# Prompt depthwise convolutions accumulated in two reserved PSUM banks, a new job-to-bank table, and the sample convolution moved wholly to GpSimd

A Trainium2 kernel in raw Bass, reviewed for correctness before it was run.

## The reference

~~~python
import math
import jax, jax.numpy as jnp
from jax import lax
import numpy as np
D_MODEL = 1024
BATCH = 1
SEQ = 256
DEPTH = 1
DEC_BATCH = 8
DEC_SEQ = 8
PAST_LEN = 2048
PAGE_SIZE = 128
D_CONF = D_MODEL
CONF_KERNEL = 31
D_SSM = D_MODEL
SSM_HEAD_DIM = 64
SSM_HEADS = D_SSM // SSM_HEAD_DIM
SSM_GROUPS = 2
SSM_HPG = SSM_HEADS // SSM_GROUPS
SSM_STATE = 128
SSM_CONV = 4
SSD_CHUNK = 128
XBC_DIM = D_SSM + 2 * SSM_GROUPS * SSM_STATE
D_MIX = D_CONF + D_SSM
IN_COLS = 2 * D_CONF + D_SSM + XBC_DIM + SSM_HEADS
MOE_GROUPS = 4
EXPERTS_PER_GROUP = 8
N_EXPERTS = MOE_GROUPS * EXPERTS_PER_GROUP
TOP_K_INNER = 2
D_EXPERT = D_MODEL // 2
EPS = 1e-6
kernel_name = 'hymba_conformer_ssd_hmoe_step'
def rmsnorm(x, g):
    xf = x.astype(jnp.float32)
    y = xf * lax.rsqrt(jnp.mean(xf * xf, axis=-1, keepdims=True) + EPS)
    return (y * g.astype(jnp.float32)).astype(x.dtype)
def layernorm(x, g, b):
    xf = x.astype(jnp.float32)
    mu = jnp.mean(xf, axis=-1, keepdims=True)
    xc = xf - mu
    y = xc * lax.rsqrt(jnp.mean(xc * xc, axis=-1, keepdims=True) + EPS)
    return (y * g.astype(jnp.float32) + b.astype(jnp.float32)).astype(x.dtype)
def causal_dwconv(buf, u, w, b):
    full = jnp.concatenate([buf.astype(u.dtype), u], axis=1)
    out = lax.conv_general_dilated(full, w[:, None, :].astype(u.dtype), window_strides=(1,),
                                   padding='VALID', dimension_numbers=('NWC', 'WIO', 'NWC'),
                                   feature_group_count=u.shape[-1])
    new_buf = full[:, full.shape[1] - (w.shape[0] - 1):]
    return out + b.astype(u.dtype), new_buf
def ssd_scan(x, dt, a, b_in, c_in, h0, chunk):
    bt, L = x.shape[0], x.shape[1]
    nc = L // chunk
    f32 = jnp.float32
    def chunked(t):
        return t.astype(f32).reshape((bt, nc, chunk) + t.shape[2:])
    xc, dtc, bc, cc = chunked(x), chunked(dt), chunked(b_in), chunked(c_in)
    acum = jnp.cumsum(dtc * a.astype(f32), axis=2)
    xdt = xc * dtc[..., None]
    causal = jnp.tril(jnp.ones((chunk, chunk), dtype=bool))[None, None, :, :, None, None]
    seg = acum[:, :, :, None] - acum[:, :, None, :]
    decay = jnp.exp(jnp.where(causal, seg, -jnp.inf))
    cb = jnp.einsum('bcign,bcjgn->bcijg', cc, bc)
    y_diag = jnp.einsum('bcijg,bcijgr,bcjgrp->bcigrp', cb, decay, xdt)
    decay_to_end = jnp.exp(acum[:, :, -1:] - acum)
    states = jnp.einsum('bcjgn,bcjgr,bcjgrp->bcgrpn', bc, decay_to_end, xdt)
    chunk_decay = jnp.exp(acum[:, :, -1])
    def step(h, inp):
        s, d = inp
        return d[..., None, None] * h + s, h
    h_last, h_prev = lax.scan(step, h0.astype(f32),
                              (jnp.moveaxis(states, 1, 0), jnp.moveaxis(chunk_decay, 1, 0)))
    h_prev = jnp.moveaxis(h_prev, 0, 1)
    y_off = jnp.einsum('bcign,bcigr,bcgrpn->bcigrp', cc, jnp.exp(acum), h_prev)
    y = (y_diag + y_off).reshape(x.shape)
    return y.astype(x.dtype), h_last.astype(h0.dtype)
def mixer(h, conf_buf, ssm_buf, ssm_h, w_in, conf_dw_w, conf_dw_b, conf_ln_g, conf_ln_b,
          ssm_conv_w, ssm_conv_b, dt_bias, a_log, d_skip, ssm_norm_g, w_out):
    bt, L, _ = h.shape
    proj = jnp.einsum('bld,de->ble', h, w_in.astype(h.dtype))
    i1, i2, i3, i4 = D_CONF, 2 * D_CONF, 2 * D_CONF + D_SSM, 2 * D_CONF + D_SSM + XBC_DIM
    u_a, u_b, z, xbc, dt_raw = proj[..., :i1], proj[..., i1:i2], proj[..., i2:i3], proj[..., i3:i4], proj[..., i4:]
    u = u_a * jax.nn.sigmoid(u_b)
    v, conf_buf_new = causal_dwconv(conf_buf, u, conf_dw_w, conf_dw_b)
    v = jax.nn.silu(layernorm(v, conf_ln_g, conf_ln_b))
    xbc_c, ssm_buf_new = causal_dwconv(ssm_buf, xbc, ssm_conv_w, ssm_conv_b)
    xbc_c = jax.nn.silu(xbc_c)
    xs = xbc_c[..., :D_SSM].reshape(bt, L, SSM_GROUPS, SSM_HPG, SSM_HEAD_DIM)
    bs = xbc_c[..., D_SSM:D_SSM + SSM_GROUPS * SSM_STATE].reshape(bt, L, SSM_GROUPS, SSM_STATE)
    cs = xbc_c[..., D_SSM + SSM_GROUPS * SSM_STATE:].reshape(bt, L, SSM_GROUPS, SSM_STATE)
    dt = jax.nn.softplus(dt_raw.astype(jnp.float32) + dt_bias.astype(jnp.float32))
    dt = dt.reshape(bt, L, SSM_GROUPS, SSM_HPG)
    a = -jnp.exp(a_log.astype(jnp.float32)).reshape(SSM_GROUPS, SSM_HPG)
    h0 = ssm_h.reshape(bt, SSM_GROUPS, SSM_HPG, SSM_HEAD_DIM, SSM_STATE)
    chunk = math.gcd(L, SSD_CHUNK)
    y, h_new = ssd_scan(xs, dt, a, bs, cs, h0, chunk)
    y = y + d_skip.astype(y.dtype).reshape(SSM_GROUPS, SSM_HPG, 1) * xs
    yz = (y.reshape(bt, L, D_SSM) * jax.nn.silu(z)).reshape(bt, L, SSM_GROUPS, D_SSM // SSM_GROUPS)
    yz = rmsnorm(yz, jnp.ones((D_SSM // SSM_GROUPS,), jnp.float32)).reshape(bt, L, D_SSM)
    y_ssm = yz * ssm_norm_g.astype(yz.dtype)
    out = jnp.einsum('ble,ed->bld', jnp.concatenate([v, y_ssm], axis=-1), w_out.astype(h.dtype))
    h_new = h_new.reshape(bt, SSM_HEADS, SSM_HEAD_DIM, SSM_STATE)
    return out, conf_buf_new, ssm_buf_new, h_new
def hier_moe(h, rg_w, rg_b, re_w, re_b, w_gate, w_up, w_down):
    shp = h.shape
    t = h.reshape(-1, shp[-1])
    tf = t.astype(jnp.float32)
    lg = tf @ rg_w.astype(jnp.float32) + rg_b.astype(jnp.float32)
    pg = jax.nn.softmax(lg, axis=-1)
    grp = jnp.argmax(lg, axis=-1)
    g1 = jnp.take_along_axis(pg, grp[:, None], axis=-1)
    le_all = jnp.einsum('td,gde->tge', tf, re_w.astype(jnp.float32)) + re_b.astype(jnp.float32)
    le = jnp.take_along_axis(le_all, grp[:, None, None], axis=1)[:, 0]
    top_v, top_i = lax.top_k(le, TOP_K_INNER)
    g2 = jax.nn.softmax(top_v, axis=-1)
    eid = grp[:, None] * EXPERTS_PER_GROUP + top_i
    combine = jnp.sum(jax.nn.one_hot(eid, N_EXPERTS, dtype=jnp.float32) * (g1 * g2)[..., None], axis=1)
    combine = combine.astype(t.dtype)
    acc = jnp.zeros_like(t)
    for e in range(N_EXPERTS):
        hid = jax.nn.silu(t @ w_gate[e].astype(t.dtype)) * (t @ w_up[e].astype(t.dtype))
        acc = acc + combine[:, e:e + 1] * (hid @ w_down[e].astype(t.dtype))
    return acc.reshape(shp)
def setup_inputs(seed: int = 0) -> dict:
    key = jax.random.key(seed)
    ks = jax.random.split(key, 32)
    n = jax.random.normal
    f = jnp.float32
    dt0 = jnp.exp(jax.random.uniform(ks[10], (DEPTH, SSM_HEADS), f, math.log(1e-3), math.log(1e-1)))
    return {
        'x_prompt': n(ks[0], (BATCH, SEQ, D_MODEL), f),
        'x_sample': n(ks[1], (DEC_BATCH, DEC_SEQ, D_MODEL), f),
        'state_conf_conv': n(ks[2], (DEPTH, DEC_BATCH, CONF_KERNEL - 1, D_CONF), f),
        'state_ssm_conv': n(ks[3], (DEPTH, DEC_BATCH, SSM_CONV - 1, XBC_DIM), f),
        'state_ssm': 0.5 * n(ks[4], (DEPTH, DEC_BATCH, SSM_HEADS, SSM_HEAD_DIM, SSM_STATE), f),
        'ln_mix': 1.0 + 0.02 * n(ks[5], (DEPTH, D_MODEL), f),
        'w_in': n(ks[6], (DEPTH, D_MODEL, IN_COLS), f) * D_MODEL ** -0.5,
        'conf_dw_w': n(ks[7], (DEPTH, CONF_KERNEL, D_CONF), f) * CONF_KERNEL ** -0.5,
        'conf_dw_b': 0.02 * n(ks[8], (DEPTH, D_CONF), f),
        'conf_ln_g': 1.0 + 0.02 * n(ks[9], (DEPTH, D_CONF), f),
        'conf_ln_b': 0.02 * n(ks[11], (DEPTH, D_CONF), f),
        'ssm_conv_w': n(ks[12], (DEPTH, SSM_CONV, XBC_DIM), f) * SSM_CONV ** -0.5,
        'ssm_conv_b': 0.02 * n(ks[13], (DEPTH, XBC_DIM), f),
        'ssm_dt_bias': dt0 + jnp.log(-jnp.expm1(-dt0)),
        'ssm_a_log': jnp.log(jax.random.uniform(ks[14], (DEPTH, SSM_HEADS), f, 1.0, 16.0)),
        'ssm_d': 1.0 + 0.1 * n(ks[15], (DEPTH, SSM_HEADS), f),
        'ssm_norm_g': 1.0 + 0.02 * n(ks[16], (DEPTH, D_SSM), f),
        'w_out': n(ks[17], (DEPTH, D_MIX, D_MODEL), f) * D_MIX ** -0.5,
        'ln_ffn': 1.0 + 0.02 * n(ks[18], (DEPTH, D_MODEL), f),
        'router_group_w': n(ks[19], (DEPTH, D_MODEL, MOE_GROUPS), f) * D_MODEL ** -0.5,
        'router_group_b': 0.01 * n(ks[20], (DEPTH, MOE_GROUPS), f),
        'router_expert_w': n(ks[21], (DEPTH, MOE_GROUPS, D_MODEL, EXPERTS_PER_GROUP), f) * D_MODEL ** -0.5,
        'router_expert_b': 0.01 * n(ks[22], (DEPTH, MOE_GROUPS, EXPERTS_PER_GROUP), f),
        'expert_w_gate': n(ks[23], (DEPTH, N_EXPERTS, D_MODEL, D_EXPERT), f) * D_MODEL ** -0.5,
        'expert_w_up': n(ks[24], (DEPTH, N_EXPERTS, D_MODEL, D_EXPERT), f) * D_MODEL ** -0.5,
        'expert_w_down': n(ks[25], (DEPTH, N_EXPERTS, D_EXPERT, D_MODEL), f) * D_EXPERT ** -0.5,
        'ln_final': 1.0 + 0.02 * n(ks[26], (D_MODEL,), f),
    }
def reference(x_prompt, x_sample, state_conf_conv, state_ssm_conv, state_ssm,
              ln_mix, w_in, conf_dw_w, conf_dw_b, conf_ln_g, conf_ln_b,
              ssm_conv_w, ssm_conv_b, ssm_dt_bias, ssm_a_log, ssm_d, ssm_norm_g, w_out,
              ln_ffn, router_group_w, router_group_b, router_expert_w, router_expert_b,
              expert_w_gate, expert_w_up, expert_w_down, ln_final):
    bp = x_prompt.shape[0]
    xp, xs = x_prompt, x_sample
    pc, ps, ph, sc, ss, sh = [], [], [], [], [], []
    for l in range(DEPTH):
        lw = (w_in[l], conf_dw_w[l], conf_dw_b[l], conf_ln_g[l], conf_ln_b[l],
              ssm_conv_w[l], ssm_conv_b[l], ssm_dt_bias[l], ssm_a_log[l], ssm_d[l], ssm_norm_g[l], w_out[l])
        mw = (router_group_w[l], router_group_b[l], router_expert_w[l], router_expert_b[l],
              expert_w_gate[l], expert_w_up[l], expert_w_down[l])
        zc = jnp.zeros((bp, CONF_KERNEL - 1, D_CONF), xp.dtype)
        zs = jnp.zeros((bp, SSM_CONV - 1, XBC_DIM), xp.dtype)
        zh = jnp.zeros((bp, SSM_HEADS, SSM_HEAD_DIM, SSM_STATE), state_ssm.dtype)
        mp, c1, c2, c3 = mixer(rmsnorm(xp, ln_mix[l]), zc, zs, zh, *lw)
        xp = xp + mp
        xp = xp + hier_moe(rmsnorm(xp, ln_ffn[l]), *mw)
        msm, d1, d2, d3 = mixer(rmsnorm(xs, ln_mix[l]), state_conf_conv[l], state_ssm_conv[l], state_ssm[l], *lw)
        xs = xs + msm
        xs = xs + hier_moe(rmsnorm(xs, ln_ffn[l]), *mw)
        pc.append(c1); ps.append(c2); ph.append(c3)
        sc.append(d1); ss.append(d2); sh.append(d3)
    y_prompt = rmsnorm(xp, ln_final)
    y_sample = rmsnorm(xs, ln_final)
    return (y_prompt, y_sample, jnp.stack(pc), jnp.stack(ps), jnp.stack(ph),
            jnp.stack(sc), jnp.stack(ss), jnp.stack(sh))
_drawn_inputs = setup_inputs
def setup_inputs(seed=0):
    import zlib
    import numpy as np
    out = dict(_drawn_inputs(seed))
    spreads = {}
    factors = {'conf_ln_g': 12.785,
     'conf_ln_b': 12.994,
     'ssm_norm_g': 9.822,
     'router_group_b': 24.202,
     'router_expert_b': 20.039,
     'ln_final': 7.836,
     'ln_ffn': 5.954}
    for name, (base, spread) in spreads.items():
        noise = np.random.default_rng([zlib.crc32(name.encode()), seed]).standard_normal(out[name].shape)
        drawn = base * np.exp(spread * noise) if base else spread * noise
        out[name] = __import__('jax').numpy.asarray(drawn.astype(out[name].dtype))
    for name, factor in factors.items():
        out[name] = (out[name] * factor).astype(out[name].dtype)
    return out
~~~

## The kernel before

This version passed the check below.

Parts that the change does not touch are left out, as marked.

~~~python
from contextlib import ExitStack
import concourse.bass as bass
from concourse import mybir
ALU = mybir.AluOpType
ACT = mybir.ActivationFunctionType
AX = mybir.AxisListType
F32 = mybir.dt.float32
I32 = mybir.dt.int32
P = 128
D = 1024
KD = D // P
TP = 256
NB, TB = 8, 8
TS = NB * TB
T = TP + TS
TILES = [(0, 128), (128, 128), (256, 64)]
NC = D // P
KW = 31
HIST = KW - 1
SW = 4
SH = SW - 1
H, HD, NS, G = 16, 64, 128, 2
XBC = D + 2 * G * NS
XC_N = XBC // P
C_UA, C_UB, C_Z, C_X, C_DT = 0, D, 2 * D, 3 * D, 3 * D + XBC
SEQ_W = HIST + TB
U_W = HIST + TP + NB * SEQ_W
XSEQ_W = SH + TB
X_W = SH + TP + NB * XSEQ_W
EPS = 1e-6
NE, EG, NG = 32, 8, 4
FE = 512
CAP = 64
MAXPASS = T // CAP
NC_POOL = 6
BIG = 8192.0
R = 6
UNIT = 4096
UNITS = ["ub0", "ua0", "ub1", "ua1", "x0", "x1", "x2", "z0", "z1", "o0", "o1", "o2", "o3"]
N_MIX = len(UNITS)
R_DWB, R_LNG, R_LNB, R_NG, N_PAR = KW, KW + 1, KW + 2, KW + 3, KW + 4
def bank_jobs():
    jobs = [(("xt", r, q), "dve") for r in range(3) for q in range(2)]
    for c in range(NC):
        jobs += [(("in", "b", c), "act")]
        if c == 0:
            jobs += [(("par",), "act"), (("spar",), "act")]
            jobs += [(("cst", h, q), "act") for h in range(2) for q in range(2)]
        jobs += [(("in", "a", c), "act")]
    jobs += [(("in", "dt", 0), "act")]
    for c in range(XC_N):
        jobs += [(("in", "x", c), "act")]
        if c == 0:
            jobs += [(("dtT",), "act")]
        if c == 1:
            jobs += [(("ut", q), "act") for q in range(2)] + [(("us", q), "act") for q in range(2)]
    for c in range(NC):
        jobs += [(("in", "z", c), "act")]
        if c == 1:
            jobs += [(("xtail", q), "act") for q in range(3)] + [(("xs", q), "act") for q in range(3)]
    jobs += [(("mean",), "dve")]
    for r in range(3):
        jobs += [(("xT", r, q), "dve") for q in range(2)] + [(("bT", r), "dve")]
# ... lines 64 to 67 left out
        if r > 0:
            jobs += [(("eb", r, q), "act") for q in range(2 if r < 2 else 1)]
        if r == 1:
            jobs += [(("hpT", q), "act") for q in range(2)]
        if r == 1:
            jobs += [(("yo", q), "dve") for q in range(2)]
        if r < 2:
            jobs += [((kind, r, q), "act" if r == 0 else "dve") for kind in ("yd", "st") for q in range(2)]
    jobs += [(("yds",), "dve")]
    jobs += [(("h0T", 0, q), "act") for q in range(2)]
    for c in range(NC):
        if c + 1 < NC:
            jobs += [(("h0T", c + 1, q), "act") for q in range(2)]
        jobs += [(("sts", c, q), "dve") for q in range(2)]
        jobs += [(("yos", c), "dve")]
    jobs += [(("rms",), "act")]
    jobs += [(("rms1",), "act")]
    jobs += [(("out", r, q), "dve") for r in range(2) for q in range(2)] + [(("outs",), "dve")]
    jobs += [(("h2", r, q), "dve") for r in range(3) for q in range(2)]
    jobs += [(("lg",), "dve"), (("rank",), "dve"), (("slots",), "dve")]
    return jobs
JOBS = bank_jobs()
J = {name: n for n, (name, _) in enumerate(JOBS)}
RANK = {}
for _who in ("act", "dve"):
    for _i, _n in enumerate([n for n, (_, who) in enumerate(JOBS) if who == _who]):
        RANK[_n] = _i
def build(nc, A, O):
    hn_dram = nc.dram_tensor("hn_scratch", (T, D), F32).ap()
    ye_dram = nc.dram_tensor("ye_scratch", (T * 4, D // 2), F32).ap()
    with ExitStack() as ctx:
        def sb(name, shape, dt=F32):
            return ctx.enter_context(nc.sbuf_tensor(name, shape, dt))
        sems = {}
        def S(name):
            if name not in sems:
                sems[name] = ctx.enter_context(nc.semaphore("s_" + name))
            return sems[name]
        bank = [ctx.enter_context(nc.psum_tensor(f"bank{i}", [P, 512], F32)) for i in range(8)]
        ring = sb("ring", [P, R, UNIT])
        xt = sb("xt", [P, 3, D])
        xtf = xt[:, :, :].rearrange("p r d -> p (r d)")
        ra = sb("region_a", [P, NC * U_W + KD * T])
        rb = sb("region_b", [P, XC_N * X_W])
        zz = sb("zz", [P, NC, T])
        vv = sb("vv", [P, NC, T])
        xc = sb("xc", [P, XC_N, T])
        yt = sb("yt", [P, NC, T])
        flat = lambda t: t[:, :, :].rearrange("p c t -> p (c t)")
        zf, vf, xcf, yf = flat(zz), flat(vv), flat(xc), flat(yt)
        ident = sb("ident", [P, P])
        tri = sb("tri", [P, P])
        later = sb("later", [P, P])
        before = sb("before", [P, P])
        trib = sb("trib", [TS, TS])
        laterb = sb("laterb", [TS, TS])
        ones = sb("ones", [P, P])
        bmask = sb("bmask", [TS, NB])
        par = sb("par", [P, NC, N_PAR])
        spar = sb("spar", [P, XC_N, SW + 1])
        lnmix = sb("lnmix", [P, KD])
# ... lines 129 to 131 left out
        dsk = sb("dsk", [P, NC])
        xs = sb("xs", [P, XC_N, TS])
        ssq = sb("ssq", [P, 8])
        rst = sb("rst", [P, 8])
# ... lines 136 to 186 left out
        def moe(n):
            at[0] += n
            assert at[0] <= NC * U_W + KD * T
            return ra[:, at[0] - n:at[0]]
        r3 = lambda t: t.rearrange("p (r n) -> p r n", r=3)
        lg = r3(moe(3 * 36))
        e1, e2, aa, pos = (r3(moe(3 * NE)) for _ in range(4))
# ... lines 194 to 204 left out
        gcur = [moe(1).bitcast(I32) for _ in range(2)]
        scur = [moe(1).bitcast(I32) for _ in range(2)]
        mcount = moe(1).bitcast(I32)
        sel0 = r3(moe(3 * CAP))
        wait_word = moe(6)
        M_SSUM, M_G1, M_M1, M_M2, M_E, M_R, M_W1, M_W2, M_S1, M_S2, M_T = range(11)
        def toks(r):
            return slice(TILES[r][0], TILES[r][0] + TILES[r][1])
        def bc(ap, shape):
            return ap.to_broadcast(shape)
        def wait(eng, sem, value):
            if isinstance(value, int) and value <= 0:
                return
            eng.wait_ge(sem, value)
        def wait_apart(eng, sem, value):
            eng.wait_ge(S("ident"), 1)
            eng.wait_ge(sem, value)
        filled = S("filled")
        free = {"act": S("act_read"), "dve": S("dve_read")}
        def take(pe, *name):
            n = J[name]
            if n >= 8:
                pe.wait_ge(free[JOBS[n - 8][1]], RANK[n - 8] + 1)
            return bank[n % 8]
        def got(eng, *name):
            eng.wait_ge(filled, J[name] + 1)
            return bank[J[name] % 8]
        def read_of(name):
            n = J[name]
            return free[JOBS[n][1]], RANK[n] + 1
        def after_read(eng, *name):
            eng.wait_ge(*read_of(name))
        ring_in = [S(f"ring_in{s}") for s in range(R)]
        def landed(eng, unit):
            n = UNITS.index(unit)
            eng.wait_ge(ring_in[n % R], 16 * (n // R + 1))
            return ring[:, n % R, :]
        slot_pre = [len([n for n in range(N_MIX) if n % R == s]) for s in range(R)]
        u_slot = [(N_MIX + m) % R for m in range(R)]
        ctx.enter_context(nc.allow_non_contiguous_dma(reason="small parameters and state rows"))
        block = ctx.enter_context(nc.Block())
        w_in = A["w_in"][0].rearrange("(p k) c -> p k c", k=KD)
        w_out = A["w_out"][0].rearrange("(c p) n -> p c n", p=P)
        def expert_src(m, e):
            w = [A["expert_w_gate"], A["expert_w_up"], A["expert_w_down"]][m % 3]
            v = w[0, bass.ds(e, 1)].rearrange("e a b -> (e a) b")
            return v.rearrange("(p k) f -> p (k f)", p=P)
        @block.sync
        def _(sp_):
            def load_x(r, sem):
                t0, n = TILES[r]
                src = A["x_prompt"][0, t0:t0 + n, :] if r < 2 else A["x_sample"].rearrange("b t d -> (b t) d")
                sp_.dma_start(xt[0:n, r, :], src).then_inc(sem, 16)
            for r in range(3):
                load_x(r, S(f"x_in{r}"))
            sp_.dma_start(lnmix[:, :], A["ln_mix"].rearrange("a (p k) -> (a p) k", k=KD)).then_inc(S("mix_in"), 16)
            last = {"ub0": ("in", "a", 3), "ua0": ("in", "a", 3), "ub1": ("in", "a", 7), "ua1": ("in", "a", 7),
                    "x0": ("in", "x", 3), "x1": ("in", "x", 7), "x2": ("in", "x", 11),
                    "z0": ("in", "z", 3), "z1": ("in", "z", 7)}
            col = {"ub": C_UB, "ua": C_UA, "x": C_X, "z": C_Z}
            def slot_free(n):
                if n >= R:
# ... lines 267 to 269 left out
                    elif old[0] == "o":
                        sp_.wait_ge(S("wo_used"), int(old[1]) + 1)
                    else:
                        sp_.wait_ge(filled, J[last[old]] + 1)
            for n, unit in enumerate(UNITS):
                slot_free(n)
                kind, i = unit[:-1], int(unit[-1])
                if kind == "o":
                    dst, src = ring[:, n % R, :].rearrange("p (c n) -> p c n", c=4), w_out[:, 4 * i:4 * i + 4, :]
                else:
                    c0 = col[kind] + 512 * i
                    dst, src = ring[:, n % R, :].rearrange("p (k c) -> p k c", k=KD), w_in[:, :, c0:c0 + 512]
                sp_.dma_start(dst, src).then_inc(ring_in[n % R], 16)
                if n == 1:
                    ld = lambda dst, src: sp_.dma_start(dst, src).then_inc(S("par_in"), 16)
                    ld(pst[0:KW, :], A["conf_dw_w"][0])
                    for row, name in ((R_DWB, "conf_dw_b"), (R_LNG, "conf_ln_g"), (R_LNB, "conf_ln_b"),
# ... lines 287 to 319 left out
            def expert_unit(i, m):
                b = m // 3
                sp_.wait_ge(S("gu_done") if m % 3 < 2 else S("dn_done"), 2 * i + b - 1)
                sp_.dma_start(ring[:, u_slot[m], :], expert_src(m, 2 * i + b)).then_inc(ring_in[u_slot[m]], 16)
            with sp_.Fori(1, NE // 2 - 1) as i:
# ... lines 325 to 342 left out
            for r, (t0, n) in enumerate(TILES):
                sp_.wait_ge(S("y_final"), r + 1)
                dst = O["y_prompt"][0, t0:t0 + n, :] if r < 2 else O["y_sample"].rearrange("b t d -> (b t) d")
                sp_.dma_start(dst, xt[0:n, r, :]).then_inc(S("y_out"), 16)
            sp_.wait_ge(S("y_out"), 48)
            sp_.wait_ge(S("hp_out"), 16)
        @block.gpsimd
        def _(pool):
# ... lines 351 to 363 left out
            link(pool.memset(xb[:, :, 0:SH], 0.0))
            sel = lambda o, pat, op, fill, base, cm: pool.affine_select(
                out=o, in_=o, compare_op=op, fill=fill, base=base, pattern=pat, channel_multiplier=cm)
            sel(ident[:, :], [[-1, P]], ALU.not_equal, 1.0, 0, 1).then_inc(S("ident"), 1)
            sel(tri[:, :], [[1, P]], ALU.is_ge, 0.0, 0, -1)
            sel(later[:, :], [[1, P]], ALU.is_ge, 1.0, 0, -1)
            sel(before[:, :], [[-1, P]], ALU.is_ge, 1.0, 0, 1)
            sel(trib[:, :], [[1, TS]], ALU.is_ge, 0.0, 0, -1)
            link(sel(laterb[:, :], [[-1, TS]], ALU.is_gt, 0.0, 0, 1))
            for m in (trib, laterb):
                v = m[:, :].rearrange("p (b i) -> p b i", b=NB)
                link(sel(v, [[-TB, NB], [0, TB]], ALU.is_ge, 0.0, 0, 1))
                link(sel(v, [[TB, NB], [0, TB]], ALU.is_ge, 0.0, TB - 1, -1))
            link(sel(bmask[:, :], [[-TB, NB]], ALU.is_ge, 0.0, 0, 1))
            link(sel(bmask[:, :], [[TB, NB]], ALU.is_ge, 0.0, TB - 1, -1))
            pool.memset(dtk[:, :, :], 0.0).then_inc(S("consts"), 1)
            for c in range(NC):
                b = c % 2
                after_read(pool, "in", "a", c)
                pool.tensor_tensor(u[:, c, HIST:HIST + TP], uac[b][:, 0:TP], sig[b][:, 0:TP], ALU.mult)
                link(pool.tensor_tensor(usc[:, c, :], uac[b][:, TP:T], sig[b][:, TP:T], ALU.mult))
                pool.tensor_copy(u_seq[:, c, :, HIST:], usc[:, c, :].rearrange("p (b t) -> p b t", b=NB))\
                    .then_inc(S("glu"), 1)
            pool.wait_ge(S("glu"), NC)
            pool.wait_ge(*read_of(("cst", 1, 1)))
            w4 = lambda w, k, n: bc(w[:, 0:n, k:k + 1].unsqueeze(3), [P, n, NB, TB])
            acc = vv[:, 0:NC_POOL, TP:T].rearrange("p c (b t) -> p c b t", b=NB)
            tmp4 = tmp[:, 0:NC_POOL * TS].rearrange("p (c b t) -> p c b t", c=NC_POOL, b=NB)
            pool.wait_ge(filled, J[("us", 1)] + 1)
            link(pool.tensor_tensor(acc, u_seq[:, 0:NC_POOL, :, 0:TB], w4(par, 0, NC_POOL), ALU.mult))
            link(pool.tensor_tensor(acc, acc, w4(par, R_DWB, NC_POOL), ALU.add))
            for k in range(1, KW):
                link(pool.tensor_tensor(tmp4, u_seq[:, 0:NC_POOL, :, k:k + TB], w4(par, k, NC_POOL), ALU.mult))
                ins = pool.tensor_tensor(acc, acc, tmp4, ALU.add)
                if k < KW - 1:
                    link(ins)
                else:
                    ins.then_inc(S("conv_s"), 1)
            pool.wait_ge(S("conv_s"), 1)
            after_read(pool, "in", "x", XC_N - 1)
            link(pool.tensor_copy(xb_seq[:, :, :, SH:], xs[:, :, :].rearrange("p c (b t) -> p c b t", b=NB)))
            acc = xc[:, :, TP:T].rearrange("p c (b t) -> p c b t", b=NB)
            tmp4 = tmp.rearrange("p (c b t) -> p c b t", c=XC_N, b=NB)
            pool.wait_ge(S("u_out"), 16 * (1 + NB))
            link(pool.tensor_tensor(acc, xb_seq[:, :, :, 0:TB], w4(spar, 0, XC_N), ALU.mult))
            link(pool.tensor_tensor(acc, acc, w4(spar, SW, XC_N), ALU.add))
            for k in range(1, SW):
                link(pool.tensor_tensor(tmp4, xb_seq[:, :, :, k:k + TB], w4(spar, k, XC_N), ALU.mult))
                ins = pool.tensor_tensor(acc, acc, tmp4, ALU.add)
                if k < SW - 1:
                    link(ins)
                else:
                    ins.then_inc(S("xconv_s"), 1)
            pool.wait_ge(S("xconv_s"), 1)
            pool.wait_ge(S("x_out"), 16 * (1 + SH))
            for r, (t0, n) in enumerate(TILES):
                sg = seg if r < 2 else segs
                pool.wait_ge(S("dte"), r + 1)
                after_read(pool, "xT", r, 1)
# ... lines 423 to 461 left out
            def gather_dma(b):
                pool.indirect_dma_start(gat[b], None, hn_dram[:, :],
                                        bass.IndirectOffsetOnAxis(ap=gcur[b][0:CAP, 0:1], axis=0),
                                        bounds_check=T - 1, oob_is_err=False).then_inc(S(f"gath{b}"), 16)
            def scatter_dma(b, sem):
                pool.indirect_dma_start(ye_dram[:, :], bass.IndirectOffsetOnAxis(ap=scur[b][:, 0:1], axis=0),
                                        yo[b], None, bounds_check=4 * T - 1, oob_is_err=False)\
                    .then_inc(sem, 16)
            pool.tensor_copy(gcur[1], gidx[:, 1:2]).then_inc(S("cur"), 1)
            pool.wait_ge(S("cur"), 1)
            gather_dma(1)
            def expert(i, b):
                e = 2 * i + b
                pool.wait_ge(S("xg_T"), e + 1)
                pool.tensor_copy(gcur[b], gidx[:, bass.ds(e + 2, 1)])
                wait(pool, S(f"scat{b}"), 16 * i)
                pool.tensor_copy(scur[b], sidx[:, bass.ds(e, 1)]).then_inc(S("cur"), 1)
                pool.wait_ge(S("cur"), e + 2)
# ... lines 480 to 516 left out
        def _(pe):
# ... lines 518 to 535 left out
            def parameters_T():
# ... lines 537 to 547 left out
                for h in range(2):
                    for q in range(2):
                        pt = take(pe, "cst", h, q)
                        for c in range(4):
                            cc = 4 * q + c
# ... lines 553 to 560 left out
            pe.wait_ge(S("wdt_in"), 16)
            project(("in", "dt", 0), None, 0)
            for c in range(XC_N):
                project(("in", "x", c), f"x{c // 4}", c % 4)
# ... lines 565 to 570 left out
                if c == 1:
                    pe.wait_ge(S("glu"), NC)
                    for q in range(2):
                        pt = take(pe, "ut", q)
                        for k in range(4):
                            ins = pe.transpose(pt[0:HIST, P * k:P * k + P], u[:, 4 * q + k, TP:TP + HIST],
                                               ident[:, :])
                        ins.then_inc(filled, 1)
                    for q in range(2):
                        pt = take(pe, "us", q)
                        for k in range(4):
                            ins = pe.transpose(pt[0:TS, P * k:P * k + P], usc[:, 4 * q + k, :], ident[:, :])
                        ins.then_inc(filled, 1)
            for c in range(NC):
                project(("in", "z", c), f"z{c // 4}", c % 4)
                if c == 1:
                    after_read(pe, "in", "x", XC_N - 1)
                    for q in range(3):
                        pt = take(pe, "xtail", q)
                        for k in range(4):
                            ins = pe.transpose(pt[0:SH, P * k:P * k + P], xb[:, 4 * q + k, TP:TP + SH], ident[:, :])
                        ins.then_inc(filled, 1)
                    for q in range(3):
                        pt = take(pe, "xs", q)
                        for k in range(4):
                            ins = pe.transpose(pt[0:TS, P * k:P * k + P], xs[:, 4 * q + k, :], ident[:, :])
                        ins.then_inc(filled, 1)
            pe.wait_ge(S("conv"), NC)
            pe.wait_ge(S("conv_s"), 1)
            pe.wait_ge(S("conv_s2"), 1)
            pt = take(pe, "mean")
            for c in range(NC):
                ins = pe.matmul(pt[:, 0:T], ones[:, :], vv[:, c, :], start=c == 0, stop=c == NC - 1)
            ins.then_inc(filled, 1)
            pe.wait_ge(S("xact"), 1)
            for r, (t0, n) in enumerate(TILES):
                m_tri, m_later = (tri, later) if r < 2 else (trib, laterb)
                tt = toks(r)
                for q in range(2):
                    pt = take(pe, "xT", r, q)
                    for k in range(4):
                        ins = pe.transpose(pt[0:n, P * k:P * k + P], xc[:, 4 * q + k, tt], ident[:, :])
                    ins.then_inc(filled, 1)
                pt = take(pe, "bT", r)
                for g in range(G):
                    ins = pe.transpose(pt[0:n, P * g:P * g + P], xc[:, NC + g, tt], ident[:, :])
                ins.then_inc(filled, 1)
                pe.wait_ge(S("dta"), 1)
                pt = take(pe, "acum", r)
                pe.matmul(pt[0:n, 0:H], m_tri[0:n, 0:n], dta[0:n, r, :], start=True, stop=True)
                pe.matmul(pt[0:n, H:2 * H], m_later[0:n, 0:n], dta[0:n, r, :], start=True, stop=True)\
# ... lines 622 to 639 left out
                if r > 0:
                    per = 4 if r < 2 else 8
                    for q in range(NC // per):
                        pt = take(pe, "eb", r, q)
# ... lines 644 to 780 left out
            after_read(pe, "slots")
            pe.wait_ge(free["act"], len([1 for _, who in JOBS if who == "act"]))
            def tokens_T(b):
                for k in range(KD):
# ... lines 785 to 812 left out
            tokens_T(0).then_inc(S("xg_T"), 1)
            def expert(i, b, last=False):
                e = 2 * i + b
                m = [u_slot[3 * b + j] for j in range(3)]
# ... lines 817 to 822 left out
                pe.wait_ge(S("xgt"), e + 1)
                wait(pe, S("hid"), e - 1)
                gate_up(b, gate, ring[:, m[1], :]).then_inc(S("gu_done"), 1)
                pe.wait_ge(S(f"gath{1 - b}"), 16 * (i + 1))
                wait(pe, S("xgt"), e)
                carry_wait(1 - b)
                tokens_T(1 - b).then_inc(S("xg_T"), 1)
                wait_apart(pe, S("hid"), e + 1)
                wait(pe, S("hidt"), e - 1)
                hidden_T(b).then_inc(S("hid_T"), 1)
                pe.wait_ge(ring_in[m[2]], 16 * (slot_pre[m[2]] + 1) + 16 * i)
                pe.wait_ge(S("hidt"), e + 1)
                wait(pe, S("yo"), e - 1)
                down(b, ring[:, m[2], :]).then_inc(S("dn_done"), 1)
            for b in range(2):
# ... lines 838 to 844 left out
            with pe.If(over > CAP):
                pe.wait_ge(S("xgt"), NE + 1)
                pe.wait_ge(S("yo"), NE)
                with pe.Fori(0, MAXPASS - 1) as q:
                    pe.wait_ge(S("sl_osel"), q + 1)
                    slot_values(bank[0]).then_inc(S("sl_slots"), 1)
                    wait_apart(pe, S("sl_idx"), q + 1)
                    with pe.Fori(0, NE) as e:
# ... lines 853 to 864 left out
        def _(act):
# ... lines 866 to 871 left out
            act.activation(rst[:, 0:3], ssq[:, 0:3], ACT.Sqrt, scale=1.0 / D, bias=ssq[:, 7:8]).then_inc(S("rt"), 1)
            ld = lambda dst, src: act.dma_start(dst, src).then_inc(S("ssm_in"), 16)
            row = lambda name, n: A[name][0:1, :].to_broadcast([P, n])
            ld(dtb[:, :], row("ssm_dt_bias", H))
# ... lines 876 to 912 left out
            act.activation(dtr, pt[0:H, 0:T], ACT.Copy).then_inc(free["act"], 1)
            def rows_out(dst, pt, q):
                act.activation(dst[:, 512 * q:512 * q + 512], pt[0:dst.shape[0], :], ACT.Copy)\
                    .then_inc(free["act"], 1)
            for c in range(XC_N):
                pt = got(act, "in", "x", c)
                act.activation(xb[:, c, SH:SH + TP], pt[:, 0:TP], ACT.Copy)
                act.activation(xs[:, c, :], pt[:, TP:T], ACT.Copy).then_inc(free["act"], 1)
                if c == 0:
                    pt = got(act, "dtT")
# ... lines 923 to 926 left out
                if c == 1:
# ... lines 928 to 933 left out
                    for b in range(NB):
                        act.dma_start(O["new_conf_conv_sample"][0, b, HIST - TB:HIST, :],
                                      us_rows[TB * b:TB * b + TB, :]).then_inc(S("u_out"), 16)
            for c in range(NC):
                pt = got(act, "in", "z", c)
# ... lines 939 to 959 left out
            act.wait_ge(S("x_out"), 16 * (1 + SH))
            act.activation(yt[:, :, :], vv[:, :, :], ACT.Square).then_inc(S("vsq"), 1)
            c4 = lambda t: t[:, :].rearrange("p (c i) -> p c i", c=4)
            for r, (t0, n) in enumerate(TILES):
# ... lines 964 to 1029 left out
            def expert(i, b):
                e = 2 * i + b
                act.wait_ge(S("gu_done"), e + 1)
                wait(act, S("hid"), e - 1)
                act.activation(sil[b], bank[b][0:CAP, :], ACT.Silu).then_inc(S("sil"), 1)
                act.wait_ge(S("hid_T"), e + 1)
                wait(act, S("dn_done"), e - 1)
                act.activation(hidt[b], bank[4 + b][:, 0:4 * CAP].rearrange("p (k s) -> p k s", k=4), ACT.Copy)\
                    .then_inc(S("hidt"), 1)
# ... lines 1039 to 1044 left out
            with act.If(over > CAP):
                with act.Fori(0, MAXPASS - 1) as q:
                    with act.Fori(0, NE) as e:
                        n = q * NE + e
                        act.wait_ge(S("sl_gu"), n + 1)
                        act.activation(sil[0], bank[0][0:CAP, :], ACT.Silu).then_inc(S("sl_sil"), 1)
                        act.wait_ge(S("sl_hT"), n + 1)
                        act.activation(hidt[0], bank[4][:, 0:4 * CAP].rearrange("p (k s) -> p k s", k=4), ACT.Copy)\
                            .then_inc(S("sl_hidt"), 1)
            for r, (t0, n) in enumerate(TILES):
# ... lines 1055 to 1063 left out
        def _(dve):
            own = [0]
            def link(ins):
                own[0] += 1
                ins.then_inc(S("dve_own"), 1)
                dve.wait_ge(S("dve_own"), own[0])
            tt_ = lambda out, a, b, op: dve.tensor_tensor(out, a, b, op)
            stt = lambda out, a, s_, b, op0, op1: dve.scalar_tensor_tensor(out=out, in0=a, scalar=s_, in1=b,
                                                                           op0=op0, op1=op1)
            dve.wait_ge(S("rt"), 1)
            link(dve.reciprocal(rst[:, 3:6], rst[:, 0:3]))
            for r, (t0, n) in enumerate(TILES):
                dve.tensor_scalar(xt[0:n, r, :], xt[0:n, r, :], rst[0:n, 3 + r:4 + r], None, ALU.mult)\
                    .then_inc(S("xn"), 1)
            dve.wait_ge(S("mix_in"), 16)
            for r, (t0, n) in enumerate(TILES):
                for q in range(2):
                    pt = got(dve, "xt", r, q)
                    v = pt[:, :].rearrange("p (k t) -> p k t", k=4)[:, :, 0:n]
                    tt_(ht[:, 4 * q:4 * q + 4, toks(r)], v,
                        bc(lnmix[:, 4 * q:4 * q + 4].unsqueeze(2), [P, 4, n]), ALU.mult).then_inc(free["dve"], 1)
            def conv(src, dst, w, bias_row, taps, chunks, ready, sem, step):
                n = 0
                for c0 in range(0, chunks, 2):
                    ready(c0 + 1)
                    for k in range(taps):
                        for c in (c0, c0 + 1):
                            v, o = src[:, c, k:k + TP], dst[:, c, 0:TP]
                            if k == 0:
                                ins = dve.tensor_scalar(o, v, w[:, c, 0:1], w[:, c, bias_row:bias_row + 1],
                                                        ALU.mult, ALU.add)
                            else:
                                dve.wait_ge(step, n if k == taps - 1 and c > c0 else n - 1)
                                ins = stt(o, v, w[:, c, k:k + 1], o, ALU.mult, ALU.add)
                            if k < taps - 1:
                                ins.then_inc(step, 1)
                                n += 1
                            else:
                                ins.then_inc(sem, 1)
            after_read(dve, "par")
            conv(u, vv, par, R_DWB, KW, NC, lambda c: dve.wait_ge(S("glu"), c + 1), S("conv"), S("tap"))
            after_read(dve, "dtT")
            dve.wait_ge(S("ssm_in"), 16 * 5)
            dve.wait_ge(S("consts"), 1)
            link(tt_(dtk[:, :, :], dtk[:, :, :], bc(dtb[:, :].unsqueeze(1), [P, 3, H]), ALU.add))
            d48 = dtk[:, :, :].rearrange("p r h -> p (r h)")
            stt(sp[:, 0, :], d48, -1.0, d48, ALU.mult, ALU.max).then_inc(S("dt_abs"), 1)
            dve.wait_ge(S("u_out"), 16 * (1 + NB))
            conv(xb, xc, spar, SW, SW, XC_N, lambda c: after_read(dve, "in", "x", c), S("xconv"), S("xtap"))
            seqs = lambda t, c: t[:, c, TP:T].rearrange("p (b t) -> p b t", b=NB)
            def conv_seqs(src, dst, w, bias_row, taps, chunks, sem, step):
                n = 0
                for k in range(taps):
                    for c in chunks:
                        v, o = src[:, c, :, k:k + TB], seqs(dst, c)
                        if k == 0:
                            ins = dve.tensor_scalar(o, v, w[:, c, 0:1], w[:, c, bias_row:bias_row + 1],
                                                    ALU.mult, ALU.add)
                        else:
                            dve.wait_ge(step, n - len(chunks) + 1)
                            ins = stt(o, v, w[:, c, k:k + 1], o, ALU.mult, ALU.add)
                        ins.then_inc(step, 1)
                        n += 1
                dve.wait_ge(step, n)
                dve.sem_inc(sem, 1)
            dve.wait_ge(filled, J[("us", 1)] + 1)
            after_read(dve, "cst", 1, 1)
            conv_seqs(u_seq, vv, par, R_DWB, KW, range(NC_POOL, NC), S("conv_s2"), S("stap"))
            dve.wait_ge(S("dt_exp"), 1)
            link(dve.tensor_scalar(sp[:, 2, :], sp[:, 1, :], 2.0, None, ALU.add))
            link(dve.reciprocal(sp[:, 2, :], sp[:, 2, :]))
            link(tt_(sp[:, 1, :], sp[:, 1, :], sp[:, 2, :], ALU.mult))
            link(tt_(sp[:, 2, :], sp[:, 1, :], sp[:, 1, :], ALU.mult))
            link(dve.tensor_scalar(sp[:, 3, :], sp[:, 2, :], 1.0 / 17, None, ALU.mult))
            for k in (15, 13, 11, 9, 7, 5, 3):
                link(stt(sp[:, 3, :], sp[:, 3, :], 1.0 / k, sp[:, 2, :], ALU.add, ALU.mult))
            link(stt(sp[:, 3, :], sp[:, 3, :], 1.0, sp[:, 1, :], ALU.add, ALU.mult))
            link(dve.tensor_scalar(sp[:, 4, :], d48, 0.0, None, ALU.max))
            link(stt(d48, sp[:, 3, :], 2.0, sp[:, 4, :], ALU.mult, ALU.add))
            stt(dta[:, :, :], dtk[:, :, :], -1.0, bc(alog[:, :].unsqueeze(1), [P, 3, H]), ALU.mult, ALU.mult)\
                .then_inc(S("dta"), 1)
            pt = got(dve, "mean")
            stt(vv[:, :, :], bc(pt[:, 0:T].unsqueeze(1), [P, NC, T]), -1.0 / D, vv[:, :, :], ALU.mult, ALU.add)\
                .then_inc(free["dve"], 1)
            after_read(dve, "mean")
            dve.sem_inc(S("v_mean"), 1)
            for r, (t0, n) in enumerate(TILES):
                sg, m_tri = (seg, tri) if r < 2 else (segs, trib)
                for q in range(2):
                    pt = got(dve, "xT", r, q)
# ... lines 1154 to 1158 left out
                pt = got(dve, "acum", r)
                dve.tensor_scalar(na[0:n, :], pt[0:n, 0:2 * H], -1.0, None, ALU.mult).then_inc(free["dve"], 1)
                pt = got(dve, "cb", r)
                tt_(cbm[0:n, :, 0:n], pt[0:n, 0:2 * P].rearrange("p (g i) -> p g i", g=G)[:, :, 0:n],
# ... lines 1163 to 1176 left out
                if r == 0:
                    after_read(dve, "var")
                    link(dve.reciprocal(yt[:, 0, :], yt[:, 0, :]))
                    tt_(vv[:, :, :], vv[:, :, :], bc(yt[:, 0:1, :], [P, NC, T]), ALU.mult).then_inc(S("v_norm"), 1)
                c4 = lambda t: t[:, :].rearrange("p (c i) -> p c i", c=4)
                if r == 1:
# ... lines 1183 to 1205 left out
            pt = got(dve, "yds")
            dve.tensor_copy(yt[:, :, TP:T], pt[:, :].rearrange("p (c i) -> p c i", c=NC)).then_inc(free["dve"], 1)
            after_read(dve, "yds")
            after_read(dve, "eb", 2, 0)
            for c in range(NC):
# ... lines 1211 to 1221 left out
                if c >= 1:
                    dve.wait_ge(S("dve_own"), own[0])
                tt_(ebs[:, c, :], ebs[:, c, :], pt[:, 0:TS], ALU.mult).then_inc(free["dve"], 1)
                after_read(dve, "yos", c)
                ins = tt_(yt[:, c, TP:T], yt[:, c, TP:T], ebs[:, c, :], ALU.add)
# ... lines 1227 to 1353 left out
            def expert(i, b):
                e = 2 * i + b
                dve.wait_ge(S("sil"), e + 1)
                wait(dve, S("hid_T"), e - 1)
                tt_(hid[b], sil[b], bank[b][CAP:P, :], ALU.mult).then_inc(S("hid"), 1)
                dve.wait_ge(S("xg_T"), e + 2)
                wait(dve, S("gu_done"), e)
                tokens(1 - b).then_inc(S("xgt"), 1)
                dve.wait_ge(S("dn_done"), e + 1)
                wait(dve, S(f"scat{b}"), 16 * i)
                dve.tensor_scalar(yo[b], bank[6 + b][:, :], wsl[:, bass.ds(e, 1)], None, ALU.mult)\
                    .then_inc(S("yo"), 1)
# ... lines 1366 to 1371 left out
            with dve.If(over > CAP):
                dve.wait_ge(S("scat0"), 16 * NE // 2)
                with dve.Fori(0, MAXPASS - 1) as q:
# ... lines 1375 to 1380 left out
                    dve.wait_ge(S("sl_slots"), q + 1)
                    slot_indices(bank[0]).then_inc(S("sl_idx"), 1)
                    wait_apart(dve, S("sl_idx"), q + 1)
                    with dve.Fori(0, NE) as e:
# ... lines 1385 to 1387 left out
                        dve.wait_ge(S("sl_sil"), n + 1)
                        tt_(hid[0], sil[0], bank[0][CAP:P, :], ALU.mult).then_inc(S("sl_hid"), 1)
                        dve.wait_ge(S("sl_dn"), n + 1)
                        dve.tensor_scalar(yo[0], bank[6][:, :], wsl[:, bass.ds(e, 1)], None, ALU.mult)\
# ... lines 1392 to 1410 left out
_INS = ["x_prompt", "x_sample", "state_conf_conv", "state_ssm_conv", "state_ssm", "ln_mix", "w_in", "conf_dw_w",
# ... lines 1412 to 1414 left out
_OUTS = [("y_prompt", (1, TP, D)), ("y_sample", (NB, TB, D)), ("new_conf_conv_prompt", (1, 1, HIST, D)),
# ... lines 1416 to 1418 left out
def kernel(**inputs):
# ... lines 1420 to 1424 left out
    for name in _INS:
        a = _np.ascontiguousarray(inputs[name])
        arrays[f"in_{name}"] = a
        ins[name] = nc.dram_tensor(f"in_{name}", a.shape, mybir.dt.from_np(a.dtype), kind="ExternalInput").ap()
    for name, shape in _OUTS:
        outs[name] = nc.dram_tensor(f"out_{name}", shape, F32, kind="ExternalOutput").ap()
# ... lines 1431 to 1434 left out
~~~

## The change

The two prompt convolutions on VectorE keep their running sums in PSUM banks 6 and 7 and write SBUF only on the last tap, so each middle tap has one SBUF tensor input and contends less with GpSimd. To free those banks, the PE jobs before `mean` rotate over six banks and the later jobs over all eight, with `BANK` and `PREV` giving each job's bank and its predecessor there. The sample-side conformer convolution, formerly split between GpSimd and VectorE, runs on GpSimd for all eight chunks, so `conv_seqs` and `conv_s2` go away.

~~~diff
--- before.py
+++ after.py
@@ -31,9 +31,8 @@
 NE, EG, NG = 32, 8, 4
 FE = 512
 CAP = 64
 MAXPASS = T // CAP
-NC_POOL = 6
 BIG = 8192.0
 R = 6
 UNIT = 4096
 UNITS = ["ub0", "ua0", "ub1", "ua1", "x0", "x1", "x2", "z0", "z1", "o0", "o1", "o2", "o3"]
@@ -87,8 +86,18 @@
     jobs += [(("lg",), "dve"), (("rank",), "dve"), (("slots",), "dve")]
     return jobs
 JOBS = bank_jobs()
 J = {name: n for n, (name, _) in enumerate(JOBS)}
+N_CONV = J[("mean",)]
+def bank_table():
+    banks, prev, last = [], [], {}
+    for n in range(len(JOBS)):
+        b = n % 6 if n < N_CONV else (n - N_CONV) % 8
+        banks.append(b)
+        prev.append(last.get(b))
+        last[b] = n
+    return banks, prev
+BANK, PREV = bank_table()
 RANK = {}
 for _who in ("act", "dve"):
     for _i, _n in enumerate([n for n, (_, who) in enumerate(JOBS) if who == _who]):
         RANK[_n] = _i
@@ -222,14 +231,14 @@
         filled = S("filled")
         free = {"act": S("act_read"), "dve": S("dve_read")}
         def take(pe, *name):
             n = J[name]
-            if n >= 8:
-                pe.wait_ge(free[JOBS[n - 8][1]], RANK[n - 8] + 1)
-            return bank[n % 8]
+            if PREV[n] is not None:
+                pe.wait_ge(free[JOBS[PREV[n]][1]], RANK[PREV[n]] + 1)
+            return bank[BANK[n]]
         def got(eng, *name):
             eng.wait_ge(filled, J[name] + 1)
-            return bank[J[name] % 8]
+            return bank[BANK[J[name]]]
         def read_of(name):
             n = J[name]
             return free[JOBS[n][1]], RANK[n] + 1
         def after_read(eng, *name):
@@ -386,15 +395,15 @@
                     .then_inc(S("glu"), 1)
             pool.wait_ge(S("glu"), NC)
             pool.wait_ge(*read_of(("cst", 1, 1)))
             w4 = lambda w, k, n: bc(w[:, 0:n, k:k + 1].unsqueeze(3), [P, n, NB, TB])
-            acc = vv[:, 0:NC_POOL, TP:T].rearrange("p c (b t) -> p c b t", b=NB)
-            tmp4 = tmp[:, 0:NC_POOL * TS].rearrange("p (c b t) -> p c b t", c=NC_POOL, b=NB)
+            acc = vv[:, 0:NC, TP:T].rearrange("p c (b t) -> p c b t", b=NB)
+            tmp4 = tmp[:, 0:NC * TS].rearrange("p (c b t) -> p c b t", c=NC, b=NB)
             pool.wait_ge(filled, J[("us", 1)] + 1)
-            link(pool.tensor_tensor(acc, u_seq[:, 0:NC_POOL, :, 0:TB], w4(par, 0, NC_POOL), ALU.mult))
-            link(pool.tensor_tensor(acc, acc, w4(par, R_DWB, NC_POOL), ALU.add))
+            link(pool.tensor_tensor(acc, u_seq[:, 0:NC, :, 0:TB], w4(par, 0, NC), ALU.mult))
+            link(pool.tensor_tensor(acc, acc, w4(par, R_DWB, NC), ALU.add))
             for k in range(1, KW):
-                link(pool.tensor_tensor(tmp4, u_seq[:, 0:NC_POOL, :, k:k + TB], w4(par, k, NC_POOL), ALU.mult))
+                link(pool.tensor_tensor(tmp4, u_seq[:, 0:NC, :, k:k + TB], w4(par, k, NC), ALU.mult))
                 ins = pool.tensor_tensor(acc, acc, tmp4, ALU.add)
                 if k < KW - 1:
                     link(ins)
                 else:
@@ -596,9 +605,8 @@
                             ins = pe.transpose(pt[0:TS, P * k:P * k + P], xs[:, 4 * q + k, :], ident[:, :])
                         ins.then_inc(filled, 1)
             pe.wait_ge(S("conv"), NC)
             pe.wait_ge(S("conv_s"), 1)
-            pe.wait_ge(S("conv_s2"), 1)
             pt = take(pe, "mean")
             for c in range(NC):
                 ins = pe.matmul(pt[:, 0:T], ones[:, :], vv[:, c, :], start=c == 0, stop=c == NC - 1)
             ins.then_inc(filled, 1)
@@ -1087,15 +1095,17 @@
                 for c0 in range(0, chunks, 2):
                     ready(c0 + 1)
                     for k in range(taps):
                         for c in (c0, c0 + 1):
-                            v, o = src[:, c, k:k + TP], dst[:, c, 0:TP]
+                            v, acc = src[:, c, k:k + TP], bank[6 + c % 2][:, 0:TP]
+                            o = acc if k < taps - 1 else dst[:, c, 0:TP]
                             if k == 0:
+                                wait(dve, sem, c - 1)
                                 ins = dve.tensor_scalar(o, v, w[:, c, 0:1], w[:, c, bias_row:bias_row + 1],
                                                         ALU.mult, ALU.add)
                             else:
                                 dve.wait_ge(step, n if k == taps - 1 and c > c0 else n - 1)
-                                ins = stt(o, v, w[:, c, k:k + 1], o, ALU.mult, ALU.add)
+                                ins = stt(o, v, w[:, c, k:k + 1], acc, ALU.mult, ALU.add)
                             if k < taps - 1:
                                 ins.then_inc(step, 1)
                                 n += 1
                             else:
@@ -1108,28 +1118,10 @@
             link(tt_(dtk[:, :, :], dtk[:, :, :], bc(dtb[:, :].unsqueeze(1), [P, 3, H]), ALU.add))
             d48 = dtk[:, :, :].rearrange("p r h -> p (r h)")
             stt(sp[:, 0, :], d48, -1.0, d48, ALU.mult, ALU.max).then_inc(S("dt_abs"), 1)
             dve.wait_ge(S("u_out"), 16 * (1 + NB))
+            dve.wait_ge(S("conv"), NC)
             conv(xb, xc, spar, SW, SW, XC_N, lambda c: after_read(dve, "in", "x", c), S("xconv"), S("xtap"))
-            seqs = lambda t, c: t[:, c, TP:T].rearrange("p (b t) -> p b t", b=NB)
-            def conv_seqs(src, dst, w, bias_row, taps, chunks, sem, step):
-                n = 0
-                for k in range(taps):
-                    for c in chunks:
-                        v, o = src[:, c, :, k:k + TB], seqs(dst, c)
-                        if k == 0:
-                            ins = dve.tensor_scalar(o, v, w[:, c, 0:1], w[:, c, bias_row:bias_row + 1],
-                                                    ALU.mult, ALU.add)
-                        else:
-                            dve.wait_ge(step, n - len(chunks) + 1)
-                            ins = stt(o, v, w[:, c, k:k + 1], o, ALU.mult, ALU.add)
-                        ins.then_inc(step, 1)
-                        n += 1
-                dve.wait_ge(step, n)
-                dve.sem_inc(sem, 1)
-            dve.wait_ge(filled, J[("us", 1)] + 1)
-            after_read(dve, "cst", 1, 1)
-            conv_seqs(u_seq, vv, par, R_DWB, KW, range(NC_POOL, NC), S("conv_s2"), S("stap"))
             dve.wait_ge(S("dt_exp"), 1)
             link(dve.tensor_scalar(sp[:, 2, :], sp[:, 1, :], 2.0, None, ALU.add))
             link(dve.reciprocal(sp[:, 2, :], sp[:, 2, :]))
             link(tt_(sp[:, 1, :], sp[:, 1, :], sp[:, 2, :], ALU.mult))
~~~

## The check

The check is the build for the chip, then a run in the instruction-level simulator with its race detector on. The run must end, and the outputs must be finite and agree with the reference within bounds. The ways it can end:

A. it passes
B. a data race: two accesses to the same memory (SBUF, PSUM or DRAM) that nothing orders, a PSUM bank conflict among them
C. a semaphore race: a wait that different increments can meet, or an increment or clear that is not ordered with a wait and can change what the wait sees
D. deadlock or hang: instructions wait on each other for ever, whether the build finds the cycle, the simulator stops, or the run times out
E. NaN or inf turns up in an output or on the way
F. wrong values: finite, but they differ from the reference by more than the check allows
G. a read of memory that was never written or still holds another tile's data, or an access out of bounds
H. the build refuses the kernel: no space, an operand or instruction that the hardware rules do not allow, or a check of the builder such as low-precision accumulation
I. the chip stops the program with an error

## The review, before the run

**Accumulator banks on VectorE.** Chunk c uses `bank[6 + c % 2][:, 0:TP]`, which is 256 fp32 words inside one 2 KiB bank.
- Tap k reads what tap k-1 wrote. For the first pair, k=1 on c0 has n=2 and waits for `step` 1; k=1 on c0+1 has n=3 and waits for 2.
- On the last tap, c0 waits for n-1 and c0+1 for n, because c0's last tap increments `sem` and not `step`. Each wait covers that chunk's own preceding tap.
- The bank is reused two chunks later. `wait(dve, sem, c - 1)` asks for 1 at c=2 and 2 at c=3, exactly the increment from chunk c-2's last tap, which is the last read of that accumulator.
- At c=0 and 1 the helper skips the wait. The second convolution starts a new semaphore, and `dve.wait_ge(S("conv"), NC)` covers both banks there.
- Increments of `conv` and `xconv` come from one in-order queue, the same pattern as `step`.

**Operand rules.** `stt(o, v, w, acc, ...)` has one PSUM tensor input; the other tensor and the pointer scalar are in SBUF. Writes to PSUM are fp32. This fits the Trainium skill's PSUM page, which allows one PSUM tensor input per VectorE instruction and requires 4-byte writes. Tap 0 overwrites, so no unwritten word is read.

**Handover of banks 6 and 7 to PE.** There are 60 jobs before `mean`, in banks 0 to 5. Jobs 60 to 65 follow jobs 54 to 59 (`in z 2..7`). Jobs 66 and 67 are the first in banks 6 and 7 and have `PREV` None, so `take` waits for nothing. PE has already passed `pe.wait_ge(S("conv"), NC)` and `pe.wait_ge(S("xact"), 1)`. `xact` must follow the activation of all of `xc`, hence `xconv` at 12, hence the last accumulator read. The ACT line is not shown, and this handover deserves the least trust.

**Six banks instead of eight.** From job 6 on, a job waits for the read of job n-6.
- `in a 0` is job 13 and waits for `par` (7).
- `us 1` is 35 and waits for `in x 0` (29).
- `in z 7` is 59 and waits for `xs 2` (53).

All of these reads precede the waiting job in ACT's own order, and the visible ACT reads need nothing from a later PE job. The visible transposes fill one bank at a time. `JOBS` and `RANK` are unchanged, and `got` uses the same table as `take`. From job 68 on the distance is again eight.

**MoE banks.** The fixed indices there come after `after_read(pe, "slots")` and the wait on all ACT reads, so the rotated numbering does not matter.

**Sample convolution.** GpSimd now writes `vv[:, 0:8, TP:T]`, disjoint from VectorE's `vv[:, c, 0:TP]`. It waits for `glu` at 8, for `cst 1 1`, the last of the four `cst` jobs that fill the history of all chunks, and for `us 1`. `tmp` needs 512 of the 768 columns that `c=XC_N` already uses. Every dependent product and sum is linked. `conv_s` now covers all chunks before `mean`; PE then orders VectorE's read of `vv`.

**Removed waits.** VectorE no longer waits for `us 1` and `cst 1 1`, but `u_out` at 16·9 implies that ACT read `us`, which follows both. No visible wait on `conv_s2` remains. A leftover in an omitted line would hang, and a leftover `NC_POOL` or `seqs` would stop the build.

**Aliases and stale data.** Columns 384 to 511 of `tmp` are used earlier than before, but early staging is finished by the `glu` and `cst` waits. Banks 6 and 7 no longer hold old PE data, so a later job that read beyond what it wrote could meet unwritten words; the visible reads match the written shapes.

**Numerics.** Tap order and fp32 arithmetic are preserved.

Chances: A 89%, B 4%, C 1%, D 2%, E 1%, F 1%, G 1%, H 1%, I 0%.

Forecast: A

## The result

The version passed the check.

## An earlier try

An earlier version of this change failed with a data race:

~~~text
RaceCondition: Single-core race (core 0)
WRITE(bank6) without proper synchronization with prior op READ(bank6) which is DVE instruction #71, but this WRITE is only synchronized with DVE instructions through #70.
Prior Instruction I-2949 : DVE TensorScalarPtr wait:S[s_tap]>=59 out=[dt.float32@vv_set:[[2560, 128], [1, 256]]] in=[dt.float32@region_a_set+30:[[7280, 128], [1, 256]], dt.float32@par_set+30:[[280, 128], [1, 1]], dt.float32@bank6_set:[[512, 128], [1, 256]]] op0=AluOpType.mult reverse0=False op1=AluOpType.add reverse1=False apply_transpose=False is_tensor_scalar_addr=False is_scalar_tensor_tensor=True is_tensor_tensor_scan=False negate_second_output=False  update:S[s_conv]++1
Current Instruction I-2953 : DVE TensorScalarPtr wait:S[s_glu]>=4 out=[dt.float32@bank6_set:[[512, 128], [1, 256]]] in=[dt.float32@region_a_set+1180:[[7280, 128], [1, 256]], dt.float32@par_set+70:[[280, 128], [1, 1]], dt.float32@par_set+101:[[280, 128], [1, 1]]] op0=AluOpType.mult reverse0=False op1=AluOpType.add reverse1=False apply_transpose=False is_tensor_scalar_addr=False is_scalar_tensor_tensor=False is_tensor_tensor_scan=False negate_second_output=False  update:S[s_tap]++1
~~~

From that version to this one:

~~~diff
--- before.py
+++ after.py
@@ -1093,18 +1093,19 @@
             def conv(src, dst, w, bias_row, taps, chunks, ready, sem, step):
                 n = 0
                 for c0 in range(0, chunks, 2):
                     ready(c0 + 1)
                     for k in range(taps):
                         for c in (c0, c0 + 1):
                             v, acc = src[:, c, k:k + TP], bank[6 + c % 2][:, 0:TP]
                             o = acc if k < taps - 1 else dst[:, c, 0:TP]
                             if k == 0:
+                                wait(dve, sem, c - 1)
                                 ins = dve.tensor_scalar(o, v, w[:, c, 0:1], w[:, c, bias_row:bias_row + 1],
                                                         ALU.mult, ALU.add)
                             else:
                                 dve.wait_ge(step, n if k == taps - 1 and c > c0 else n - 1)
                                 ins = stt(o, v, w[:, c, k:k + 1], acc, ALU.mult, ALU.add)
                             if k < taps - 1:
                                 ins.then_inc(step, 1)
                                 n += 1
                             else:
@@ -1112,18 +1113,19 @@
             after_read(dve, "par")
             conv(u, vv, par, R_DWB, KW, NC, lambda c: dve.wait_ge(S("glu"), c + 1), S("conv"), S("tap"))
             after_read(dve, "dtT")
             dve.wait_ge(S("ssm_in"), 16 * 5)
             dve.wait_ge(S("consts"), 1)
             link(tt_(dtk[:, :, :], dtk[:, :, :], bc(dtb[:, :].unsqueeze(1), [P, 3, H]), ALU.add))
             d48 = dtk[:, :, :].rearrange("p r h -> p (r h)")
             stt(sp[:, 0, :], d48, -1.0, d48, ALU.mult, ALU.max).then_inc(S("dt_abs"), 1)
             dve.wait_ge(S("u_out"), 16 * (1 + NB))
+            dve.wait_ge(S("conv"), NC)
             conv(xb, xc, spar, SW, SW, XC_N, lambda c: after_read(dve, "in", "x", c), S("xconv"), S("xtap"))
             dve.wait_ge(S("dt_exp"), 1)
             link(dve.tensor_scalar(sp[:, 2, :], sp[:, 1, :], 2.0, None, ALU.add))
             link(dve.reciprocal(sp[:, 2, :], sp[:, 2, :]))
             link(tt_(sp[:, 1, :], sp[:, 1, :], sp[:, 2, :], ALU.mult))
             link(tt_(sp[:, 2, :], sp[:, 1, :], sp[:, 1, :], ALU.mult))
             link(dve.tensor_scalar(sp[:, 3, :], sp[:, 2, :], 1.0 / 17, None, ALU.mult))
             for k in (15, 13, 11, 9, 7, 5, 3):
                 link(stt(sp[:, 3, :], sp[:, 3, :], 1.0 / k, sp[:, 2, :], ALU.add, ALU.mult))
~~~

## Why

**Reuse of an accumulator two chunks later.** This is the place the earlier try decides. Chunk c accumulates in `bank[6 + c % 2]`, so chunk 2 overwrites what chunk 0's last tap reads. Without the wait, the detector reported exactly that pair:
- The prior instruction reads `bank6`, writes `vv` and updates `s_conv`. It waits for `s_tap` 59, and its source is `region_a_set+30`, which is chunk 0, tap 30.
- The current one writes `bank6` from `region_a_set+1180`. `U_W` is 30+256+8·38 = 590, so this is chunk 2, tap 0.

The numbers count out. VectorE issues one reciprocal, three scalings and six `ht` products before the convolution, so chunk 0's tap 0 is its instruction 11 and its tap 30 is instruction 71. Chunk 1's tap 29 is instruction 70. Chunk 1's last tap waits for `step` 60, which instruction 70 posts, so the queue was known complete "through #70" and no further. Chunk 0's last tap increments `sem`, and nothing on VectorE waited for that.

`wait(dve, sem, c - 1)` supplies the missing edge. Chunk 2 waits for 1 (chunk 0) and chunk 3 for 2 (chunk 1), and so on up each pair. Chunks 0 and 1 skip it because the helper returns for values of zero or less. A limit one smaller would be zero at chunk 2 and be skipped, which leaves the reported race (not run).

**Dependent taps.** For the first pair, tap 30 of chunk 0 waits for 59, its own tap 29, and chunk 1 waits for 60. The earlier log confirms the 59. Earlier taps wait for `n - 1`, again the chunk's own previous tap.

**From the first convolution to the second.** The second starts `xconv` at zero, so its chunks 0 and 1 skip the helper. `dve.wait_ge(S("conv"), NC)` covers the last reads of both banks. A wait stands before it too: `link(tt_(dtk[:, :, :], ...))` follows the first convolution in the same queue and is waited for through `dve_own`. By the prefix form of the message, that wait should already cover the convolution. The two waits were added together, so whether the second was needed is not settled (not run without it).

**Banks 6 and 7 to PE.** There are 60 jobs before `mean`, in banks 0 to 5. Jobs 66 and 67 are the first in banks 6 and 7, with `PREV` None, so `take` adds no wait there. PE has already passed `pe.wait_ge(S("conv"), NC)` and `pe.wait_ge(S("xact"), 1)`. The line that increments `xact` is not printed. The pass under the race detector shows that the handover is ordered.

**Six banks.** `take` and `got` both use `BANK`, and `PREV` follows the same table. Leaving `got` on the modulo-eight form would have had most readers look in other banks (not run). The run ended, so the shorter reuse distance made no cycle.

**Sample convolution.** GpSimd writes `vv[:, 0:NC, TP:T]`, VectorE writes columns `0:TP`, and the two are disjoint. `conv_s` now stands for all eight chunks. The producer of `conv_s2` and PE's wait on it were removed together; keeping that wait alone would have left PE waiting for ever (not run).

**Operands and numbers.** Each tap has at most one PSUM tensor input (tap 0 has none) and writes fp32, tap 0 overwrites the bank, and the tap order is unchanged.

## On a chip

The pass says nothing about speed, and whether the PSUM accumulators and the all-GpSimd sample convolution gain time is open; the Trainium skill's SBUF page says that a VectorE instruction with two SBUF inputs contends with a GpSimd instruction that reads SBUF, and that one with at most one SBUF input, outside the 2-port modes, does not. Nothing shown measures this kernel on a chip.

## The review in hindsight

The forecast was right. The deciding step was "`wait(dve, sem, c - 1)` asks for 1 at c=2 and 2 at c=3, exactly the increment from chunk c-2's last tap, which is the last read of that accumulator". That is the pair the earlier try failed on, and the review identified the last tap as the reader to wait for. It also noted that this tap posts `sem` and not `step`, which is why the `step` waits alone could not cover it.

The handover of banks 6 and 7 rested on an inference about `xact`, and the review said so; the run closed it.

One thing was left out. The review names `dve.wait_ge(S("conv"), NC)`, rightly, as covering both banks for the second convolution, but does not mention that the `dve_own` wait inside `link(tt_(dtk[:, :, :], ...))` comes between the two convolutions and appears to give the same order. This does not affect the forecast.

## What to carry to other kernels

When a result that had its own place per chunk moves to a few rotating accumulators, look for the first write of the chunk that takes an accumulator over, and find a wait, there or before it on the same engine, that covers the previous user's last read. That last read may post a different semaphore from the other steps, so waits on the step counter can stop one instruction short. Program order on one engine did not satisfy the race detector here: a write after a read on VectorE still needed a semaphore.
